# A change to a kernel

A Trainium2 kernel in raw Bass. Each change is traced through the code before it is run; then its result is given, and at the end why.

## The inputs

From the reference program:

~~~python
D_MODEL = 1024
BATCH = 1
SEQ = 512
DEPTH = 2
CHUNK = 64
D_FF = 2816
SSD_WIDTH = D_MODEL // 2
SSD_HEAD_DIM = 64
SSD_HEADS = SSD_WIDTH // SSD_HEAD_DIM
SSD_GROUPS = 2
SSD_STATE = 64
SSD_CONV = 4
SSD_CONV_DIM = SSD_WIDTH + 2 * SSD_GROUPS * SSD_STATE
HG_WIDTH = D_MODEL - SSD_WIDTH
HG_HEADS = 8
HG_VAL_HEAD = HG_WIDTH // HG_HEADS
HG_KEY_HEAD = 64
HG_KEY_DIM = HG_HEADS * HG_KEY_HEAD
HG_CHUNK = 16
D_MIX = SSD_WIDTH + HG_WIDTH
D_PROJ = SSD_WIDTH + SSD_CONV_DIM + SSD_HEADS + 2 * HG_KEY_DIM + 2 * HG_WIDTH
NORM_EPS = 1e-6
kernel_name = "hymba_ssd_hgrn2_macaron_trunk"
_drawn_inputs = setup_inputs
def setup_inputs(seed: int = 0) -> dict:
    key = jax.random.key(seed)
    ks = jax.random.split(key, 24)
    f32 = jnp.float32
    def nrm(k, shape, fan_in):
        return jax.random.normal(k, shape, f32) * (fan_in ** -0.5)
    def gain(k, shape):
        return 1.0 + 0.05 * jax.random.normal(k, shape, f32)
    u = jax.random.uniform(ks[11], (DEPTH, SSD_HEADS), f32)
    dt0 = jnp.exp(u * (jnp.log(0.1) - jnp.log(0.001)) + jnp.log(0.001))
    dt_bias = dt0 + jnp.log(-jnp.expm1(-dt0))
    return {
        "x": jax.random.normal(ks[0], (BATCH, SEQ, D_MODEL), f32),
        "ffn1_norm": gain(ks[1], (DEPTH, D_MODEL)),
        "ffn1_w_gate": nrm(ks[2], (DEPTH, D_MODEL, D_FF), D_MODEL),
        "ffn1_w_up": nrm(ks[3], (DEPTH, D_MODEL, D_FF), D_MODEL),
        "ffn1_w_down": nrm(ks[4], (DEPTH, D_FF, D_MODEL), D_FF),
        "mix_norm": gain(ks[5], (DEPTH, D_MODEL)),
        "w_in": nrm(ks[6], (DEPTH, D_MODEL, D_PROJ), D_MODEL),
        "ssd_conv_w": nrm(ks[7], (DEPTH, SSD_CONV, SSD_CONV_DIM), SSD_CONV),
        "ssd_conv_b": 0.02 * jax.random.normal(ks[8], (DEPTH, SSD_CONV_DIM), f32),
        "ssd_dt_bias": dt_bias,
        "ssd_a_log": jnp.log(jax.random.uniform(ks[9], (DEPTH, SSD_HEADS), f32, 1.0, 16.0)),
        "ssd_d": gain(ks[10], (DEPTH, SSD_HEADS)),
        "ssd_norm_w": gain(ks[12], (DEPTH, SSD_WIDTH)),
        "hg_lb_logits": 0.5 * jax.random.normal(ks[13], (DEPTH, HG_KEY_DIM), f32),
        "hg_norm_w": gain(ks[14], (DEPTH, HG_VAL_HEAD)),
        "w_out": nrm(ks[15], (DEPTH, D_MIX, D_MODEL), D_MIX),
        "ffn2_norm": gain(ks[16], (DEPTH, D_MODEL)),
        "ffn2_w_gate": nrm(ks[17], (DEPTH, D_MODEL, D_FF), D_MODEL),
        "ffn2_w_up": nrm(ks[18], (DEPTH, D_MODEL, D_FF), D_MODEL),
        "ffn2_w_down": nrm(ks[19], (DEPTH, D_FF, D_MODEL), D_FF),
        "final_norm": gain(ks[20], (D_MODEL,)),
    }
def setup_inputs(seed=0):
    import zlib
    import numpy as np
    out = dict(_drawn_inputs(seed))
    spreads = {}
    factors = {'ssd_conv_b': 2.851}
    for name, (base, spread) in spreads.items():
        noise = np.random.default_rng([zlib.crc32(name.encode()), seed]).standard_normal(out[name].shape)
        drawn = base * np.exp(spread * noise) if base else spread * noise
        out[name] = __import__('jax').numpy.asarray(drawn.astype(out[name].dtype))
    for name, factor in factors.items():
        out[name] = (out[name] * factor).astype(out[name].dtype)
    return out
~~~

## The kernel

This version passes the check below. Parts that the changes do not touch are left out, as marked.

~~~python
import numpy as np
import concourse.bass as bass
from concourse import mybir
from concourse.alu_op_type import AluOpType as ALU
from contextlib import ExitStack
F32 = mybir.dt.float32
F32R = mybir.dt.float32r
I32 = mybir.dt.int32
ACT = mybir.ActivationFunctionType
AX = mybir.AxisListType
P = 128
DEPTH = 2
T = 512
TC = T // P
D = 1024
KD = D // P
# ... lines 17 to 25 left out
EPS = 1e-6
# ... lines 27 to 38 left out
AT = {kp: n for n, kp in enumerate(PROJ)}
# ... lines 40 to 45 left out
for _n, (_kind, _) in enumerate(PROJ):
# ... lines 47 to 49 left out
def mix_row(n, k0=0):
    if n < 0:
        return VALUES_AFTER + 1 + k0 // 2
# ... lines 53 to 59 left out
LAST_BLOCK = {n: MIX0 + i for i, (n, _, _) in enumerate(PBLOCKS)}
# ... lines 61 to 63 left out
CW = WN + 3 * KD
CB = CW + 6 * 4
# ... lines 66 to 69 left out
NEGA = DTB + 8
NIN = NEGA + 8
LB = NIN
OLB = LB + NP
NCOL = OLB + NP
CONV_B, CONV_C = 4, 5
# ... lines 76 to 84 stand in the diff
        self.sem, self.per, self.first = sem, per, before + credit + 1
    def upto(self, l, k):
        return l * self.per + (k + self.first)
class Steps:
    def __init__(self, eng, sem):
        self.eng, self.sem, self.base, self.n = eng, sem, 0, 0
    def did(self, ins):
        ins.then_inc(self.sem, 1)
        self.n += 1
    def settle(self):
        self.eng.wait_ge(self.sem, self.base + self.n)
def trunk_kernel(nc, x_cols, cols, first_norm, logits, lead, up1, dn1, mix, dt_in, up2, dn2, out):
    ctx = ExitStack()
    with ctx:
        def sb(name, shape, dt=F32, at=ctx):
            return at.enter_context(nc.sbuf_tensor(name, shape, dt))
        def ev(name, per=0, before=0, credit=0):
            return Event(ctx.enter_context(nc.semaphore(name)), per, before, credit)
        par = sb("par", [P, NCOL])
        par_all = sb("par_all", [P, DEPTH, NCOL])
        first = sb("first", [P, KD])
        lg = sb("lg", [P, DEPTH, NP])
        lt = sb("lt", [P, 3, NP])
        lp = sb("lp", [P, DEPTH, NP])
        spare = sb("spare", [1, 1])
        rt = sb("rt", [P, TC])
        rh = sb("rh", [P, TC * 8])
        rg = sb("rg", [P, TC])
        headsum = sb("headsum", [P, NP * 8])
        dtw = sb("dtw", [P, KD, 8])
        sel = sb("sel", [P, 8])
        ones = sb("ones", [P, 1])
        pick2 = sb("pick2", [40, 8], F32R)
        ROW = 4 * T
        gap = -((nc.sbuf_base + 31) // 32 * 32) % ROW // 4
        if gap:
            sb("pad", [P, gap])
        assert nc.sbuf_base % ROW == 0, nc.sbuf_base
        hhi = sb("hhi", [P, KD, T], F32R)
        hlo = sb("hlo", [P, KD, T], F32R)
# ... lines 125 to 127 left out
        arena = sb("arena", [P, REGION // 4])
        raw = sb("raw", [P, NS, BW])
        whi = sb("whi", [P, NS, BW], F32R)
        wlo = sb("wlo", [P, NS, BW], F32R)
        x = sb("x", [P, KD, T])
        r = sb("r", [P, T])
        acbs = sb("acbs", [40, T], F32R)
        acc = sb("acc", [P, T])
        sq = sb("sq", [P, T])
# ... lines 137 to 143 stand in the diff
            assert start + kib * 1024 + 4 * int(np.prod(shape[1:])) <= REGION, name
            return nc.alloc_sbuf_tensor_at(name, shape, dt, offset=base + start + int(kib * 1024))
        ahi = place("ahi", [P, NJ, T], 0, F32R)
        alo = place("alo", [P, NJ, T], 44, F32R)
        stage = place("stage", [P, TC, D], 0)
        sq8 = place("sq8", [P, KD, T], 72)
# ... lines 150 to 164 left out
        e1 = [put(f"e1_{i}", [P, T], kib) for i, kib in enumerate((12, 50))]
        e2 = [put(f"e2_{i}", [P, T], kib) for i, kib in enumerate((14, 52))]
        e4 = [put(f"e4_{i}", [P, T], kib) for i, kib in enumerate((16, 54))]
        kdt = put("kdt", [P, TC, P], 20)
        w1 = [put(f"w1_{i}", [P, T], kib) for i, kib in enumerate((18, 56))]
# ... lines 170 to 173 left out
        e3 = [put(f"e3_{i}", [P, T], kib) for i, kib in enumerate((42, 60))]
# ... lines 175 to 197 left out
        ohi = put("ohi", [P, NP, T], 4, F32R)
        olo = [put(f"olo{p}", [P, T], kib, F32R) for p, kib in enumerate((40, 2, 60, 58))]
        eh = u2
        ps = ctx.enter_context(nc.psum_tensor("ps", [P, 8, T], F32))
        def bank(i):
# ... lines 203 to 208 stand in the diff
        loaded = ev("loaded")
        gain_in = ev("gain_in")
        x_in = [ev(f"x_in{m}") for m in range(KD)]
        lead_in = [ev(f"lead_in{q}") for q in range(NS)]
        lead_high = ev("lead_high")
# ... lines 214 to 220 left out
        par_set = ev("par_set", 1)
        lg_max = ev("lg_max")
        lg_exp = ev("lg_exp")
        x_tile = ev("x_tile", 3 * KD, credit=2)
        x_high = ev("x_high", 3 * KD, KD)
# ... lines 226 to 231 stand in the diff
        g_out = ev("g_out", 2 * NJ, credit=2)
        u_out = ev("u_out", 2 * NJ, credit=2)
        silu_g = ev("silu_g", 2 * NJ)
        hid = ev("hid", 2 * NJ)
        hid_high = ev("hid_high", 2 * NJ)
        hid_low = ev("hid_low", 2 * NJ)
        dve_step = ctx.enter_context(nc.semaphore("dve_step"))
# ... lines 239 to 312 left out
        out_turned = ev("out_turned")
# ... lines 314 to 317 left out
        def _(sp):
# ... lines 319 to 323 left out
            with sp.Fori(0, DEPTH) as l:
                def load(w, q, dst, src):
                    sp.wait_ge(split.sem, split.upto(l, w - NS))
                    sp.dma_start(dst, src).then_inc(full[q].sem, 16)
                def ffn(wb, up, dn, i0):
# ... lines 329 to 331 left out
                    for m in range(KD):
                        for s, (j0, j1) in enumerate(DN_PIECES):
# ... lines 334 to 336 left out
                for i, (n, k0, k1) in enumerate(PBLOCKS):
                    w = MIX0 + i
                    if n < 0:
                        load(w, w % NS, raw[:, w % NS, :], mix[l, mix_row(n, k0)])
                    else:
                        load(w, w % NS, raw[:, w % NS, 0:(k1 - k0) * P],
                             mix[l, mix_row(n), :, k0 * P:k1 * P])
# ... lines 344 to 349 left out
                sp.wait_ge(dt_w.sem, dt_w.upto(l, 0))
# ... lines 351 to 358 left out
        def _(pool):
            def made(ins, n):
                ins.then_inc(consts.sem, 1)
                pool.wait_ge(consts.sem, n)
            made(pool.memset(ident[:], 0.0), 1)
            made(pool.affine_select(out=ident[:], in_=ident[:], compare_op=ALU.not_equal, fill=1.0, base=0,
# ... lines 365 to 378 left out
            with pool.Fori(1, DEPTH * W // NS + 1) as i:
# ... lines 380 to 383 left out
        @block.scalar
        def _(act):
            act.dma_start(first[:], first_norm).then_inc(gain_in.sem, 16)
            act.dma_start(par_all[:, :, 0:NIN], cols).then_inc(loaded.sem, 16)
            act.dma_start(lg[:], logits).then_inc(loaded.sem, 16)
            act.dma_start(dtw[:], dt_in[0]).then_inc(dtw_in.sem, 16)
# ... lines 390 to 400 stand in the diff
                q = m % NS
                act.wait_ge(x_in[m].sem, 16)
                act.activation(hhi[:, m, :], x[:, m, :], ACT.Copy, scale=first[:, m:m + 1]).then_inc(x_high.sem, 1)
                if m < NS:
                    act.wait_ge(lead_in[q].sem, 16)
                    act.activation(whi[:, q, 0:LW], raw[:, q, 0:LW], ACT.Copy).then_inc(lead_high.sem, 1)
# ... lines 407 to 410 left out
                if m == NS - 1:
                    act.wait_ge(lg_max.sem, 1)
                    act.activation(lg[:], lg[:], ACT.Exp).then_inc(lg_exp.sem, 1)
                    act.activation(par_all[:, :, NEGA:NEGA + 8], par_all[:, :, NEGA:NEGA + 8], ACT.Exp)\
                       .then_inc(lg_exp.sem, 1)
            with act.Fori(0, DEPTH) as l:
                def hi(w, q=None):
                    q = w % NS if q is None else q
                    act.wait_ge(full[q].sem, 16 * ((w - q) // NS + l * (W // NS)) + 16)
                    act.wait_ge(blk.sem, blk.upto(l, w - NS))
                    act.activation(whi[:, q, :], raw[:, q, :], ACT.Copy).then_inc(high.sem, 1)
                def hi_i(wb, i, q):
                    act.wait_ge(full[q].sem, 16 * (wb // NS + 1) + 16 * i + l * (16 * W // NS))
                    act.wait_ge(blk.sem, blk.upto(l, wb + q - NS) + NS * i)
                    act.activation(whi[:, q, :], raw[:, q, :], ACT.Copy).then_inc(high.sem, 1)
                def ffn(c, wb, k0, gain0):
                    def hidden(i, first):
                        for jj in range(2):
                            k = NJ * c + jj
                            if first:
                                hi_i(wb + NS, i, 2 * jj)
                            act.wait_ge(g_out.sem, g_out.upto(l, k) + 2 * i)
                            act.activation(g2[:, jj, :], g2[:, jj, :], ACT.Silu).then_inc(silu_g.sem, 1)
                            if not first:
                                hi_i(wb + NS, i, 2 * jj)
                            act.wait_ge(hid.sem, hid.upto(l, k) + 2 * i)
                            act.activation(ahi[:, 2 * i + jj, :], u2[:, jj, :], ACT.Copy).then_inc(hid_high.sem, 1)
                            hi_i(wb + NS, i, 2 * jj + 1)
                    hidden(0, True)
                    with act.Fori(1, NJ // 2) as i:
                        hidden(i, False)
                    for m in range(KD):
# ... lines 443 to 449 stand in the diff
                def ready(e, k=0):
                    act.wait_ge(e.sem, e.upto(l, k))
                def do(e, out, in_, f, **kw):
                    act.activation(out, in_, f, **kw).then_inc(e.sem, 1)
                def do_tanh(kind, src):
# ... lines 455 to 459 left out
                def conv_start(t, n):
                    i = {"B": CONV_B, "C": CONV_C}.get(t, t)
                    ready(proj_out, n)
                    do(conv_first, conv_src(t), xr[:, 0:T], ACT.Identity,
                       scale=par[:, CW + 4 * i:CW + 4 * i + 1], bias=par[:, CB + i:CB + i + 1])
# ... lines 465 to 467 left out
                def plain_tanh(kind, p):
                    ready(proj_out, AT[kind, p])
                    do_tanh((kind, p), g2[:, 0, :])
                def hg_exps(p):
                    ready(dist, 2 * p)
                    do(hexp, e2[p % 2][:], e1[p % 2][:], ACT.Exp, scale=-1.0)
                    do(hexp, e1[p % 2][:], e1[p % 2][:], ACT.Exp)
                    do(hexp, e3[p % 2][:], b[:, p, :], ACT.Exp)
                    ready(dist, 2 * p + 1)
                    do(hexp, e4[p % 2][:], e4[p % 2][:], ACT.Exp)
# ... lines 478 to 480 left out
                def values_copy():
                    ready(blk, LAST_BLOCK[-1])
                    for c in range(TC):
                        do(v_tok, vt[:, c, :], bank(4 + c), ACT.Copy, scale=rt[:, c:c + 1])
# ... lines 485 to 493 left out
                def ssd_exps(p):
                    for h in range(2):
# ... lines 496 to 499 left out
                        do(sums_exp, eh[:, h, :], bank(4 + h), ACT.Exp)
                    if p:
                        ready(y_done, p - 1)
                    for h in range(2):
                        k = 2 * p + h
                        for c in range(TC):
                            do(seg, lm[:, h, c * P:(c + 1) * P], in_tiles(bank(4 + h))[:, c, :], ACT.Relu,
                               scale=-1.0, bias=dts[:, 1, c, k:k + 1])
                    for h in range(2):
                        k = 2 * p + h
                        ready(seg, TC * k + TC - 1)
                        do(seg_exp, lm[:, h, :], lm[:, h, :], ACT.Exp, scale=-1.0)
# ... lines 512 to 519 left out
                def gate_log(p):
                    ready(f_gate, p)
                    act.activation(vt[:, p, :], km[:, p, :], ACT.Ln, bias=1.0)
                    do(f_log, b[:, p, :], km[:, p, :], ACT.Ln, scale=par[:, LB + p:LB + p + 1], bias=1.0)
                def gate_inverse(p):
                    ready(f_log, p)
                    do(f_inv, inv[p][:], vt[:, p, :], ACT.Exp, scale=-1.0)
                def chunk_decays():
# ... lines 528 to 530 left out
                    act.activation(dq[:, :, 1:CT], ends(0, CT - 1), ACT.Exp)
                    act.activation(dk[:, :, 0:CT - 1], ends(1, CT), ACT.Exp)
                    act.activation(df[0][:, :, 0:CT // 2 - 1], ends(1, CT // 2), ACT.Exp)
                    act.activation(df[1][:, :, 1:CT // 2], ends(CT // 2, CT - 1), ACT.Exp)
                    act.activation(f2[:, :, 0:CT:4], ends(1, CT, 4), ACT.Exp)
                    do(decay, f2[:, :, 3:CT:4], ends(2, CT, 4), ACT.Exp)
                def keep_up(n):
                    for i, (nn, _, _) in enumerate(PBLOCKS):
                        if nn == n:
                            hi(MIX0 + i + NS)
                for n, (kind, pr) in enumerate(PROJ):
# ... lines 542 to 545 left out
                    if kind == "f":
                        ready(proj_out, n)
                        do(f_exp, km[:, pr, :], g2[:, pr % 2, :], ACT.Exp, scale=-1.0)
# ... lines 549 to 554 left out
                    if n == AT["f", 1]:
                        ready(dt_abs)
                        do(dt_exp, wend[:], wend[:], ACT.Exp)
                    if n in (AT["f", 1], AT["f", 3]):
                        gate_log(pr - 1)
                        if pr == 1:
                            ready(dt_exp)
                            do(dt_log, wend[:], wend[:], ACT.Ln, bias=1.0)
                        gate_log(pr)
                    if n == VALUES_AFTER:
# ... lines 565 to 572 left out
                        do(to_end_exp, wend[:], wend[:], ACT.Exp)
# ... lines 574 to 614 left out
                            ssd_hi(1)
                            ssd_sq(3)
                        hg_hi(pr)
                ssd_hi(2)
                ssd_hi(3)
                for m in range(KD):
# ... lines 621 to 629 stand in the diff
        def _(dve):
            own = Steps(dve, dve_step)
            did, settle = own.did, own.settle
            tt, ts, stt = dve.tensor_tensor, dve.tensor_scalar, dve.scalar_tensor_tensor
            def rsqrt(e, rms, bk, at, n, scale):
                src, minus_half, tmp = (bank(bk)[:, at + i * n:at + i * n + n] for i in range(3))
                did(ts(minus_half, src, -0.5 * scale, -0.5 * EPS, ALU.mult, ALU.add))
                settle()
                did(ts(rms[:].bitcast(I32), minus_half.bitcast(I32), -0.5, MAGIC, ALU.mult, ALU.add))
                for step in range(3):
                    settle()
                    did(tt(tmp, minus_half, rms[:], ALU.mult))
                    settle()
                    did(tt(tmp, tmp, rms[:], ALU.mult))
                    settle()
                    ins = stt(rms[:], tmp, 1.5, rms[:], ALU.add, ALU.mult)
                    if step < 2:
# ... lines 647 to 658 stand in the diff
                stt(hlo[:, m, :], x[:, m, :], gain, hhi[:, m, :].bitcast(F32), ALU.mult, ALU.subtract)\
                    .then_inc(x_low.sem, 1)
            def sum_of_squares(l, k):
                m = k % KD
                dve.wait_ge(x_sq.sem, x_sq.upto(l, k))
                if m == 0:
                    dve.tensor_copy(acc[:], sq[:]).then_inc(x_sum.sem, 1)
                else:
                    dve.wait_ge(x_sum.sem, x_sum.upto(l, k - 1))
                    tt(acc[:], acc[:], sq[:], ALU.add).then_inc(x_sum.sem, 1)
            def norm(l, ph):
                dve.wait_ge(norm_sum.sem, norm_sum.upto(l, ph))
                rsqrt(norm_rms, rt, NORM, 0, TC, 1.0 / D)
            def norm_copy(l, ph):
                dve.wait_ge(norm_spread.sem, norm_spread.upto(l, ph))
                did(dve.tensor_copy(r[:], bank(NORM)))
            for e, n in ((g_out, 2), (u_out, 2), (proj_out, 3), (x_tile, 2), (tanh_used, 2)):
# ... lines 676 to 682 stand in the diff
                settle()
                did(tt(sel[:], sel[:], ident[:, i:i + 8], ALU.add))
            def lead_low(m):
                q, part = m % NS, slice(m // NS * LW, m // NS * LW + LW)
                dve.wait_ge(high.sem if m >= NS else lead_high.sem, q + 1)
                tt(wlo[:, q, part], raw[:, q, part], whi[:, q, part].bitcast(F32), ALU.subtract)\
                    .then_inc(lead_split.sem, 1)
            def first_sum(m):
                dve.wait_ge(x_sq.sem, m + 1)
                if m == 1:
                    tt(acc[:], sq8[:, 0, :], sq8[:, 1, :], ALU.add).then_inc(x_sum.sem, 1)
                elif m:
                    dve.wait_ge(x_sum.sem, m)
                    tt(acc[:], acc[:], sq8[:, m, :], ALU.add).then_inc(x_sum.sem, 1)
            dve.sem_inc(x_sum.sem, 1)
            for m in range(KD):
                low_part(0, m - KD, first[:, m:m + 1])
                lead_low(m)
                if m == 1:
                    dve.wait_ge(loaded.sem, 32)
                    did(tt(lt[:, 0, :], lg[:, 0, :], lg[:, 1, :], ALU.max))
                    settle()
                    tt(lg[:], lg[:], lt[:, 0:1, :].to_broadcast([P, DEPTH, NP]), ALU.subtract)\
# ... lines 706 to 710 left out
            with dve.Fori(0, DEPTH) as l:
                own.base, own.n = l * DVE_STEPS + ahead, 0
                dve.wait_ge(dve_step, own.base)
                dve.wait_ge(x_low.sem, x_low.upto(l, -1))
                dve.wait_ge(lg_exp.sem, 2)
                dve.tensor_copy(par[:, 0:NIN], par_all[:, l, 0:NIN]).then_inc(par_set.sem, 1)
                dve.wait_ge(par_set.sem, par_set.upto(l, 0))
                def ready(e, k=0):
                    dve.wait_ge(e.sem, e.upto(l, k))
                def made(e, ins):
                    ins.then_inc(e.sem, 1)
                def alone():
                    settle()
                    did(dve.memset(spare[:], 0.0))
                def col(c):
                    return par[:, c:c + 1]
                def gate_bounds():
                    did(ts(par[:, CW:SN], par[:, CW:SN], 0.5, None, ALU.mult))
                    did(ts(par[:, NEGA:NEGA + 8], par[:, NEGA:NEGA + 8], -1.0, None, ALU.mult))
                    did(tt(lt[:, 0, :], lg[:, 0, :], lg[:, 1, :], ALU.add))
                    settle()
                    did(dve.reciprocal(lt[:, 1, :], lt[:, 0, :]))
                    settle()
                    did(tt(lp[:], lg[:], lt[:, 1:2, :].to_broadcast([P, DEPTH, NP]), ALU.mult))
                    settle()
                    did(tt(lt[:, 2, :], lp[:, 0, :], lp[:, 1, :], ALU.add))
                    did(tt(par_all[:, 0, LB:LB + NP], lp[:, 0, :], lp[:, 0, :], ALU.subtract))
                    settle()
                    did(tt(par_all[:, 1, LB:LB + NP], lt[:, 2, :], lp[:, 0, :], ALU.subtract))
                    settle()
                    did(dve.tensor_copy(par[:, LB:LB + NP], par_all[:, l, LB:LB + NP]))
                    did(ts(par[:, OLB:OLB + NP], par_all[:, l, LB:LB + NP], -1.0, 1.0, ALU.mult, ALU.add))
                def ffn(c, wb, k0, gain0):
# ... lines 744 to 746 left out
                    with dve.Fori(0, NJ // 2) as i:
                        for jj in range(2):
                            k = NJ * c + jj
                            dve.wait_ge(blk.sem, blk.upto(l, wb + 2 * jj) + NS * i)
                            made(g_out, tt(g2[:, jj, :], bank(jj), r[:], ALU.mult))
                            dve.wait_ge(blk.sem, blk.upto(l, wb + 2 * jj + 1) + NS * i)
                            made(u_out, tt(u2[:, jj, :], bank(2 + jj), r[:], ALU.mult))
                            dve.wait_ge(u_out.sem, u_out.upto(l, k) + 2 * i)
                            dve.wait_ge(silu_g.sem, silu_g.upto(l, k) + 2 * i)
                            made(hid, tt(u2[:, jj, :], g2[:, jj, :], u2[:, jj, :], ALU.mult))
                            dve.wait_ge(hid_high.sem, hid_high.upto(l, k) + 2 * i)
                            made(hid_low, tt(alo[:, 2 * i + jj, :], u2[:, jj, :],
# ... lines 759 to 769 stand in the diff
                settle()
                dve.wait_ge(dtw_in.sem, dtw_in.upto(l, 15))
                made(dt_w, tt(wg[:, :, 0:8], dtw[:], par[:, WN:WN + KD].unsqueeze(2).to_broadcast([P, KD, 8]),
                              ALU.mult))
                norm(l, 1)
                def evac(n):
# ... lines 776 to 778 left out
                    if kind == "f":
                        made(proj_out, tt(g2[:, p % 2, :], src, r[:], ALU.mult))
                    elif kind in ("B", "C", "xs"):
                        made(proj_out, tt(xr[:, 3:T + 3], src, r[:], ALU.mult))
                    else:
# ... lines 784 to 786 left out
                        made(proj_out, stt(g2[:, 0, :], src, 0.5, r[:], ALU.mult, ALU.mult))
                def silu(kind, half, dst, e=None):
                    i = TANHS.index(kind)
                    ready(tanh, i)
                    made(tanh_used, stt(dst, th[:, i % 2, :], 1.0, half, ALU.add, ALU.mult))
                def gate_bound(p):
                    ready(f_exp, p)
                    made(f_gate, ts(km[:, p, :], km[:, p, :], BIG, None, ALU.min))
                def log_gate(p):
                    ready(f_log, p)
                    did(tt(b[:, p, :], b[:, p, :], vt[:, p, :], ALU.subtract))
                    settle()
                    made(f_sum, dve.tensor_tensor_scan(b[:, p, :], keep16[:], b[:, p, :], 0.0,
                                                       ALU.mult, ALU.add))
# ... lines 801 to 807 left out
                def dt_first():
                    ready(dt_tokens)
                    did(tt(dts[:, 0], in_heads(0), rt[:].unsqueeze(2).to_broadcast([P, TC, 8]), ALU.mult))
                    settle()
                    did(tt(dts[:, 0], dts[:, 0], each_tile(par[:, DTB:DTB + 8]), ALU.add))
                    settle()
                    made(dt_abs, stt(wend[:], dts[:, 0], -1.0, dts[:, 0], ALU.mult, ALU.min))
                def dt_rest():
                    ready(dt_log)
                    did(stt(dts[:, 0], dts[:, 0], 0.0, wend[:], ALU.max, ALU.add))
                    settle()
                    made(dt_made, tt(dts[:, 1], dts[:, 0], each_tile(par[:, NEGA:NEGA + 8]), ALU.mult))
                def dt_out():
# ... lines 821 to 823 left out
                    settle()
                    made(dt_tok, tt(ahl[:, :, 32:40], in_heads(1), ahl[:, :, 0:8].bitcast(F32), ALU.subtract))
                def convolve(t):
                    dst = {"B": bf[:], "C": cf[:]}[t] if isinstance(t, str) else xs[:, t % 2, :]
                    i = {"B": CONV_B, "C": CONV_C}.get(t, t)
                    ready(conv_first, CONVS.index(t))
                    for k in range(1, 4):
                        if k > 1:
                            settle()
                        ins = stt(dst, xr[:, k:T + k], col(CW + 4 * i + k), dst, ALU.mult, ALU.add)
                        if k < 3:
                            did(ins)
                        else:
                            made(conv, ins)
                    ready(conv, CONVS.index(t))
                def conv_out(t):
                    dst = {"B": bf[:], "C": cf[:]}[t] if isinstance(t, str) else xs[:, t % 2, :]
                    silu(("cv", t), dst, dst)
# ... lines 842 to 857 left out
                def hg_k(p):
                    ready(hexp, 4 * p)
                    made(key_mul, stt(e2[p % 2][:], km[:, p, :], col(OLB + p), e2[p % 2][:], ALU.mult, ALU.mult))
                    ready(hexp, 4 * p + 3)
                    made(key_mul, stt(e4[p % 2][:], km[:, p, :], col(OLB + p), e4[p % 2][:], ALU.mult, ALU.mult))
                def q_silu(p):
                    ready(proj_out, AT["q", p])
                    silu(("q", p), g2[:, 0, :], g2[:, 1, :])
                def hg_q(p):
                    ready(tanh_used, TANHS.index(("q", p)))
                    ready(hexp, 4 * p + 1)
                    made(query_mul, tt(e1[p % 2][:], g2[:, 1, :], e1[p % 2][:], ALU.mult))
                    ready(hexp, 4 * p + 2)
                    made(query_mul, tt(e3[p % 2][:], g2[:, 1, :], e3[p % 2][:], ALU.mult))
                def hg_tables():
# ... lines 873 to 875 left out
                    def products(dst, decays, firsts):
                        did(dve.tensor_tensor_scan(dst, decays, firsts, 0.0, ALU.mult, ALU.add))
# ... lines 878 to 881 left out
                    settle()
# ... lines 883 to 885 left out
                def times(p, dst, src, table, cs, js, j=CT):
# ... lines 887 to 890 left out
                    made(level, tt(by_chunk(dst, j)[:, cs, js, :], by_chunk(src, j)[:, cs, js, :],
# ... lines 892 to 916 left out
                def hg_states(p):
                    ready(contrib, p)
                    did(dve.tensor_copy(hs[:, 0, :], bank(3)[:, 0:HALF]))
                    for c in range(1, TC - 1):
                        settle()
                        ins = stt(hs[:, c, :], hs[:, c - 1, :], dtile[:, TC * p + c:TC * p + c + 1],
# ... lines 923 to 960 left out
                def ssd_states(p):
# ... lines 962 to 965 left out
                    for c in range(2, TC):
                        for h in range(2):
# ... lines 968 to 970 left out
                            ins = stt(st[gg, c, hh], st[gg, c - 1, hh], eh[gg, h, c * P - P + P - 1:c * P - P + P],
# ... lines 972 to 977 left out
                def ssd_gate(p):
# ... lines 979 to 981 left out
                    did(stt(y2[:, p % 3, :], xs[:, p % 2, :], col(DC + p), bank(7), ALU.mult, ALU.add))
                    settle()
                    made(y_gated, tt(y2[:, p % 3, :], y2[:, p % 3, :], zs[:, p % 2, :], ALU.mult))
                def group_rsqrt(g):
                    ready(group_sum, g)
                    rsqrt(group_norm, rg, 6, GROUP0, TC, 1.0 / (SSD_W // 2))
                def ssd_norm(p):
                    ready(group_spread, p // 2)
                    made(ssd_y, stt(y2[:, p % 3, :], y2[:, p % 3, :], col(SN + p), bank(7), ALU.mult, ALU.mult))
# ... lines 991 to 993 left out
                def hg_norm(p, bk):
                    ready(head_spread, p)
                    made(head_used, stt(b[:, p, :], b[:, p, :], col(HN), bank(bk), ALU.mult, ALU.mult))
# ... lines 997 to 1011 left out
                did(ts(first8[:], keep16[:, 0:2 * NP * TC * CT:2], -1.0, 1.0, ALU.mult, ALU.add))
                did(ts(first4[:], keep16[:, 0:4 * NP * TC * CT // 2:4], -1.0, 1.0, ALU.mult, ALU.add))
                norm_copy(l, 1)
                settle()
                for n, (kind, pr) in enumerate(PROJ):
# ... lines 1017 to 1036 left out
                    if n == AT["q", 0]:
# ... lines 1038 to 1040 left out
                        settle()
# ... lines 1042 to 1062 left out
                    if n == AT["g", 0]:
                        ready(proj_out, n)
                        silu(("g", 0), g2[:, 0, :], gs[:, 0, :])
                        cb_mask()
                    if kind == "xs":
# ... lines 1068 to 1074 left out
                        if pr == 1:
                            ready(head_sum)
                            rsqrt(head_norm, rh, 7, 0, TC * 8, 1.0 / HALF)
# ... lines 1078 to 1084 left out
                    if kind == "z":
# ... lines 1086 to 1089 left out
                        silu(("z", pr), g2[:, 0, :], zs[:, pr % 2, :])
# ... lines 1091 to 1093 left out
                    if n == AT["g", 1]:
                        ssd_states(3)
                        ready(proj_out, n)
                        silu(("g", 1), g2[:, 0, :], gs[:, 1, :])
# ... lines 1098 to 1103 left out
                    if n == AT["g", 2]:
                        ready(proj_out, n)
                        silu(("g", 2), g2[:, 0, :], gs[:, 0, :])
# ... lines 1107 to 1111 left out
                silu(("g", 3), g2[:, 0, :], gs[:, 1, :])
# ... lines 1113 to 1118 left out
                ssd_lo(3)
                for m in range(KD):
                    def mixed(m):
                        ready(blk, OUT0 + m)
                        return stt(x[:, m, :], bank(MIXED[m]), 1.0, x[:, m, :], ALU.mult, ALU.add)
                    residual(l, KD + m, col(WN + KD + m), mixed)
# ... lines 1125 to 1135 stand in the diff
        def _(pe):
            mm = pe.matmul
            pe.wait_ge(consts.sem, 10)
            def products(dst, q, piece, moving, start, stop):
                s = slice(piece * P, piece * P + P)
                mh, ml = moving
                mm(dst, whi[:, q, s], mh, start=start, stop=False)
                mm(dst, whi[:, q, s], ml, start=False, stop=False)
                return mm(dst, wlo[:, q, s], mh, start=False, stop=stop)
            def norm_products(l, ph):
                pe.wait_ge(x_sum.sem, x_sum.upto(l, KD * ph - 1))
                for c in range(TC):
                    last = mm(bank(NORM)[:, c:c + 1], acc[:, c * P:(c + 1) * P], ones[:, 0:1],
                              start=True, stop=True)
                last.then_inc(norm_sum.sem, 1)
            def spread(e, dst, rms):
                for c in range(TC):
                    last = mm(dst[:, c * P:(c + 1) * P], rms[:, c:c + 1].to_broadcast([P, P]), ident[:],
                              start=True, stop=True)
                last.then_inc(e.sem, 1)
            def norm_spreads(l, ph):
                pe.wait_ge(norm_rms.sem, norm_rms.upto(l, ph))
                spread(norm_spread, bank(NORM), rt)
            def h_tile(k):
                return hhi[:, k, :], hlo[:, k, :]
            with pe.Fori(0, DEPTH) as l:
                def ready(e, k=0):
                    pe.wait_ge(e.sem, e.upto(l, k))
                def norm_steps(ph, n, k):
                    if n == 0 and k in (0, KD - 1):
                        ready(x_low, KD * ph - KD + (KD - 2 if k == 0 else KD - 1))
                    if (n, k) == (0, 5):
                        norm_products(l, ph)
                    if (n, k) == (1, 3):
                        norm_spreads(l, ph)
                def ffn(c, wb):
                    ph = 2 * c
                    def begin(i, q):
                        jj, kind = q // 2, q % 2
                        free = (g_out, u_out)[kind]
                        pe.wait_ge(free.sem, free.upto(l, NJ * c + jj - 2) + 2 * i)
                        pe.wait_ge(split.sem, split.upto(l, wb + q) + NS * i)
                    def begin_lead(q):
                        jj, kind = q // 2, q % 2
                        free = (g_out, u_out)[kind]
                        pe.wait_ge(free.sem, free.upto(l, NJ * c + jj - 2))
# ... lines 1182 to 1185 left out
                    def up_staggered():
                        for step in range(KD + NS - 1):
                            for q in range(NS):
                                k = step - q
                                if k == 0:
                                    if c == 0:
                                        begin_lead(q)
                                    else:
                                        begin(0, q)
                                        if q in (1, 2):
                                            ready(x_tile, KD + MIXED.index(3 - q))
                                if c == 0 and k == KD // 2:
                                    ready(split, wb + q)
                                if q == 0 and k < KD:
                                    ready(x_low, KD * ph - KD + k)
# ... lines 1201 to 1204 left out
                            if step == KD - 2:
                                norm_products(l, ph)
# ... lines 1207 to 1217 left out
                    with pe.Fori(0, 2) as i:
                        for mm4 in range(4):
                            pe.wait_ge(x_tile.sem, x_tile.upto(l, KD * ph + mm4 - 2) + 4 * i)
                            for s, (j0, j1) in enumerate(DN_PIECES):
                                w = wb + UP_BLOCKS + 3 * mm4 + s
                                ready(hid_low, NJ * c + j1 - 1)
                                pe.wait_ge(split.sem, split.upto(l, w) + 12 * i)
# ... lines 1225 to 1231 left out
                def values(i, w):
                    q = w % NS
                    for c in range(TC):
                        for kk in range(2):
                            k = 2 * i + kk
                            rows = slice(kk * T, kk * T + T)
                            mm(bank(4 + c), hhi[:, k, cols_of(c)], whi[:, q, rows], start=k == 0, stop=False)
                            mm(bank(4 + c), hlo[:, k, cols_of(c)], whi[:, q, rows], start=False, stop=False)
                            last = mm(bank(4 + c), hhi[:, k, cols_of(c)], wlo[:, q, rows],
                                      start=False, stop=k == KD - 1)
                    last.then_inc(blk.sem, 1)
                def dt_products():
                    ready(dt_w)
                    for k in range(KD):
                        g = 32 * (k % 4)
                        last = mm(bank(7)[g:g + 32, :], wg[:, k, :], x[:, k, :], start=k < 4, stop=k >= 4)
                    last.then_inc(dt_raw.sem, 1)
                def dt_select():
                    ready(dt_copied)
                    for c in range(TC):
                        last = mm(bank(3)[:, c * 8:c * 8 + 8], dtq[:, cols_of(c)], sel[:], start=True, stop=True)
                    last.then_inc(dt_tokens.sem, 1)
                def dt_cumulate():
                    ready(dt_made)
                    mm(bank(3)[:, TC * 8:2 * TC * 8], causal[:], dts[:, 1].rearrange("p c h -> p (c h)"),
                       start=True, stop=True).then_inc(dt_sums.sem, 1)
                def chunk_ends():
                    ready(dt_tok)
                    mm(bank(3)[:, 2 * TC * 8:3 * TC * 8], ident[:, P - 1:P].to_broadcast([P, P]),
                       dts[:, 1].rearrange("p c h -> p (c h)"), start=True, stop=True).then_inc(last_sums.sem, 1)
                def sums_turn():
                    ready(to_end)
                    for c in range(TC):
                        last = mm(bank(3)[0:40, cols_of(c)], ahl[:, c, :].bitcast(F32), ident[:], start=True, stop=True)
                    last.then_inc(acb_turned.sem, 1)
                def b_turn():
                    ready(tanh_used, TANHS.index(("cv", "B")))
                    for c in range(TC):
                        last = pe.transpose(bank(4)[:, cols_of(c)], bf[:, cols_of(c)], ident[:])
                    last.then_inc(b_turned.sem, 1)
                def cb_products():
                    ready(tanh_used, TANHS.index(("cv", "C")))
                    ready(score_masked, 5)
                    for c in range(TC):
                        for g in range(2):
                            gg = slice(HALF * g, HALF * g + HALF)
                            last = mm(bank(5 + g)[:, cols_of(c)], bf[gg, cols_of(c)], cf[gg, cols_of(c)],
# ... lines 1279 to 1373 left out
                def ssd_contribs(p):
# ... lines 1375 to 1380 left out
                    for c in range(TC - 1):
                        last = mm(bank(6)[gg, cols_of(c)], bt[:, c, gg], xde[:, c, :], start=True, stop=True)
                    last.then_inc(s_contrib.sem, 1)
                def ssd_outs(p):
# ... lines 1385 to 1393 left out
                    for c in range(TC):
                        for h in range(2):
                            hh = slice(HALF * h, HALF * h + HALF)
                            mm(bank(7)[hh, cols_of(c)], xdt[:, c, hh], lm[:, h, cols_of(c)],
                               start=c == 0, stop=False, skip_group_check=True)
                    for c in range(1, TC):
                        for h in range(2):
                            hh = slice(HALF * h, HALF * h + HALF)
                            last = mm(bank(7)[hh, cols_of(c)], st[gg, c, hh], cx[gg, h, cols_of(c)],
                                      start=False, stop=c == TC - 1, skip_group_check=True)
                    last.then_inc(y_done.sem, 1)
                def head_sums():
                    ready(o_out, 2 * NP - 1)
                    for c in range(TC):
                        for p in range(NP):
                            last = mm(bank(7)[:, 8 * c:8 * c + 8], km[:, p, cols_of(c)], headsum[:, 8 * p:8 * p + 8],
                                      start=p == 0, stop=p == NP - 1)
                    last.then_inc(head_sum.sem, 1)
                def head_spreads(p, bk):
# ... lines 1413 to 1416 left out
                    for c in range(TC):
                        for h in range(2):
                            k = 8 * c + 2 * p + h
                            last = mm(bank(bk)[HALF * h:HALF * h + HALF, cols_of(c)],
                                      rh[:, k:k + 1].to_broadcast([P, HALF]), ident[:], start=True, stop=True)
                    last.then_inc(head_spread.sem, 1)
                def group_sums(g):
                    ready(y_sq, 2 * g + 1)
                    ready(s_state, 2 * g + 1)
                    for c in range(TC):
                        dst = bank(6)[:, GROUP0 + c:GROUP0 + c + 1]
                        mm(dst, sq[:, cols_of(c)], ones[:, 0:1], start=True, stop=False)
                        last = mm(dst, sqb[:, cols_of(c)], ones[:, 0:1], start=False, stop=True)
# ... lines 1430 to 1434 left out
                for i, (n, k0, k1) in enumerate(PBLOCKS):
                    w = MIX0 + i
                    ready(split, w)
                    if n < 0:
                        values(k0 // 2, w)
                        if k0 == 0:
                            chunk_ends()
                        if k0 == 4:
# ... lines 1443 to 1446 left out
                    if k0 == 0:
                        ready(proj_out, n - 3)
                    for k in range(k0, k1):
# ... lines 1450 to 1456 left out
                        last = products(bank(n % 3), w % NS, k - k0, h_tile(k), k == 0, k == KD - 1)
# ... lines 1458 to 1519 left out
                    out_products(m, LATE).then_inc(blk.sem, 1)
                for m in range(4, KD):
                    ready(split, OUT0 + m)
                    if m < 6:
                        ready(x_tile, KD + m - 4)
# ... lines 1525 to 1543 stand in the diff
    a = {k: np.asarray(v) for k, v in inputs.items()}
    def tile_cols(v):
        return np.moveaxis(v.reshape(*v.shape[:-1], -1, P), -1, -2)
    def k_major(w, j0, n):
        w = w[:, :, j0:j0 + n]
        return w.reshape(w.shape[0], -1, P, n).transpose(0, 2, 1, 3)
# ... lines 1550 to 1552 left out
    def up(gate, up_):
        t = np.stack([col_tiles(gate), col_tiles(up_)], axis=2)
        return np.ascontiguousarray(t.reshape(DEPTH, UP_BLOCKS, P, BW))
    def rows8(v):
        return np.broadcast_to(v[:, None, :], (DEPTH, P, 8))
    following = np.concatenate([a["ffn1_norm"][1:], a["final_norm"][None]])
    cols = np.concatenate([
        tile_cols(a["mix_norm"]), tile_cols(a["ffn2_norm"]), tile_cols(following),
        a["ssd_conv_w"].reshape(DEPTH, 4, 6, P).transpose(0, 3, 2, 1).reshape(DEPTH, P, 24),
# ... lines 1562 to 1571 left out
    blocks = [k_major(w_in, starts[kind] + P * p, P).reshape(DEPTH, P, BW) for kind, p in PROJ]
    values = k_major(w_in, starts["i"], 4 * P)
    blocks[VALUES_AFTER + 1:VALUES_AFTER + 1] = [values[:, :, 2 * i:2 * i + 2].reshape(DEPTH, P, BW) for i in range(VALUES)]
# ... lines 1575 to 1591 left out
~~~

## The check

Each version is built for the chip and then run in the instruction-level simulator with its race detector on. The run must end, and the outputs must be finite and agree with the reference within bounds. A version can fail by a data race, a semaphore race, a deadlock, NaN or inf, wrong values, a read of memory that it has not written, or a refusal by the build. The simulator fills memory that was never written with NaN and refuses most reads of bytes that still belong to an earlier tile.

## Change 1, to the kernel above

~~~diff
--- before.py
+++ after.py
@@ -76,9 +76,10 @@
 LW = BW // 2
 OUT_PIECES = [(half, c) for half in range(2) for c in range(TC)]
 OUT_BANKS = (0, 1, 2, 3, 4, 5, 7, 6)
+OUT_FRONT, OUT_BACK = (1, 2, 5, 7), (3, 4, 6, 8)
 TANHS = ([("q", 0), ("q", 1), ("cv", "B"), ("q", 2), ("cv", "C"), ("q", 3), ("g", 0)]
          + [x for p in range(NP) for x in (("cv", p), ("z", p))] + [("g", 1), ("g", 2), ("g", 3)])
-DVE_STEPS = 152
+DVE_STEPS = 160
 CONVS = ["B", "C", 0, 1, 2, 3]
 class Event:
     def __init__(self, sem, per=0, before=0, credit=0):
@@ -137,7 +138,6 @@
         g2 = sb("g2", [P, 2, T])
         u2 = sb("u2", [P, 2, T])
         ident = sb("ident", [P, P])
-        identr = sb("identr", [P, P], F32R)
         causal = sb("causal", [P, P])
         keep16 = sb("keep16", [P, T])
         def place(name, shape, kib, dt=F32, start=0):
@@ -203,6 +203,8 @@
             return ps[:, i, :]
         def in_tiles(ap):
             return ap.rearrange("p (c t) -> p c t", c=TC)
+        def gain_diag(m):
+            return g2[:].rearrange("p a t -> p (a t)")[:, m * P:m * P + P]
         DOWN, NORM = 4, 6
         MIXED = (4, 5, 1, 2, 4, 5, 7, 6)
         GROUP0 = (TC - 1) * P
@@ -226,6 +228,9 @@
         x_low = ev("x_low", 3 * KD, KD)
         x_sq = ev("x_sq", 3 * KD, KD)
         x_sum = ev("x_sum", 3 * KD, KD)
+        diag = ev("diag", 1)
+        last_log = ev("last_log")
+        last_exp = ev("last_exp")
         norm_sum = ev("norm_sum", 3)
         norm_rms = ev("norm_rms", 3)
         norm_spread = ev("norm_spread", 3)
@@ -390,11 +395,14 @@
             def squares(l, k):
                 act.wait_ge(x_sum.sem, x_sum.upto(l, k - 1))
                 act.activation(sq[:], x[:, k % KD, :], ACT.Square).then_inc(x_sq.sem, 1)
-            def residual(l, k, gain):
+            def residual(l, k, gain, sum_first=False):
                 m = k % KD
                 act.wait_ge(x_tile.sem, x_tile.upto(l, k))
+                if sum_first:
+                    squares(l, k)
                 act.activation(hhi[:, m, :], x[:, m, :], ACT.Copy, scale=gain).then_inc(x_high.sem, 1)
-                squares(l, k)
+                if not sum_first:
+                    squares(l, k)
             act.preload_act_table_set("exp_and_others")
             act.wait_ge(gain_in.sem, 16)
             for m in range(KD):
@@ -443,7 +451,7 @@
                         w = wb + UP_BLOCKS + 3 * m
                         hi(w + NS)
                         hi(w + 1 + NS)
-                        residual(l, k0 + m, par[:, gain0 + m:gain0 + m + 1])
+                        residual(l, k0 + m, par[:, gain0 + m:gain0 + m + 1], c == 1 and m == KD - 1)
                         hi(w + 2 + NS)
                 act.wait_ge(par_set.sem, par_set.upto(l, 0))
                 ffn(0, 0, 0, WN)
@@ -621,9 +629,15 @@
                     hi(OUT0 + m + NS)
                     residual(l, KD + m, par[:, WN + KD + m:WN + KD + m + 1])
                 ffn(1, FFN2, 2 * KD, WN + 2 * KD)
+            act.preload_act_table_set("natural_log_exp_and_others")
+            act.wait_ge(norm_sum.sem, norm_sum.upto(DEPTH, 0))
+            act.activation(rt[:], bank(NORM)[:, 0:TC], ACT.Ln, scale=1.0 / D, bias=first[:, 0:1])\
+               .then_inc(last_log.sem, 1)
+            act.wait_ge(last_log.sem, 1)
+            act.activation(rt[:], rt[:], ACT.Exp, scale=-0.5).then_inc(last_exp.sem, 1)
             act.wait_ge(norm_rms.sem, norm_rms.upto(DEPTH, 0))
             for c in range(TC):
-                act.wait_ge(out_turned.sem, c + 1)
+                act.wait_ge(out_turned.sem, OUT_FRONT[c])
                 act.activation(stage[:, c, 0:T], bank(OUT_BANKS[c]), ACT.Copy,
                                scale=rt[:, c:c + 1]).then_inc(out_act.sem, 1)
         @block.vector
@@ -647,12 +661,13 @@
                         did(ins)
                     else:
                         ins.then_inc(e.sem, 1)
-            def residual(l, k, gain, update):
+            def residual(l, k, gain, update, sum_first=False):
                 update(k % KD).then_inc(x_tile.sem, 1)
-                low_and_sum(l, k, gain)
-            def low_and_sum(l, k, gain):
+                if sum_first:
+                    sum_of_squares(l, k)
                 low_part(l, k, gain)
-                sum_of_squares(l, k)
+                if not sum_first:
+                    sum_of_squares(l, k)
             def low_part(l, k, gain):
                 m = k % KD
                 dve.wait_ge(x_high.sem, x_high.upto(l, k))
@@ -676,7 +691,6 @@
                 for _ in range(n):
                     dve.sem_inc(e.sem, 1)
             dve.wait_ge(consts.sem, 10)
-            did(dve.tensor_copy(identr[:], ident[:]))
             did(tt(pick2[:], ident[0:40, 0:8], ident[0:40, 32:40], ALU.add))
             did(tt(sel[:], ident[:, 0:8], ident[:, 32:40], ALU.add))
             for i in (64, 96):
@@ -759,11 +773,20 @@
                                              ahi[:, 2 * i + jj, :].bitcast(F32), ALU.subtract))
                     if c == 0:
                         gate_bounds()
+                    else:
+                        did(dve.memset(first[:, 0:1], EPS))
+                        settle()
+                        for m in range(KD):
+                            ins = ts(gain_diag(m), ident[:], col(gain0 + m), None, ALU.mult)
+                            if m < KD - 1:
+                                did(ins)
+                            else:
+                                made(diag, ins)
                     for m in range(KD):
                         def down(m):
                             ready(blk, wb + UP_BLOCKS + 3 * m + 2)
                             return stt(x[:, m, :], bank(DOWN + m % 2), 0.5, x[:, m, :], ALU.mult, ALU.add)
-                        residual(l, k0 + m, col(gain0 + m), down)
+                        residual(l, k0 + m, col(gain0 + m), down, c == 1 and m == KD - 1)
                 ffn(0, 0, 0, WN)
                 did(dve.memset(wg[:].rearrange("p k m -> p (k m)"), 0.0))
                 did(dve.memset(ahl[:].bitcast(F32).rearrange("p c m -> p (c m)"), 0.0))
@@ -1125,11 +1148,19 @@
                 ffn(1, FFN2, 2 * KD, WN + 2 * KD)
                 assert own.n == DVE_STEPS, own.n
             own.base, own.n = ahead + DEPTH * DVE_STEPS, 0
-            dve.wait_ge(norm_sum.sem, norm_sum.upto(DEPTH, 0))
-            rsqrt(norm_rms, rt, NORM, 0, TC, 1.0 / D)
+            dve.wait_ge(last_log.sem, 1)
+            minus_half, tmp = (bank(NORM)[:, i * TC:i * TC + TC] for i in (1, 2))
+            did(ts(minus_half, bank(NORM)[:, 0:TC], -0.5 / D, -0.5 * EPS, ALU.mult, ALU.add))
+            dve.wait_ge(last_exp.sem, 1)
+            settle()
+            did(tt(tmp, minus_half, rt[:], ALU.mult))
+            settle()
+            did(tt(tmp, tmp, rt[:], ALU.mult))
+            settle()
+            stt(rt[:], tmp, 1.5, rt[:], ALU.add, ALU.mult).then_inc(norm_rms.sem, 1)
             dve.wait_ge(norm_rms.sem, norm_rms.upto(DEPTH, 0))
             for c in range(TC):
-                dve.wait_ge(out_turned.sem, TC + c + 1)
+                dve.wait_ge(out_turned.sem, OUT_BACK[c])
                 dve.tensor_scalar(stage[:, c, T:2 * T], bank(OUT_BANKS[TC + c]), rt[:, c:c + 1], None,
                                   ALU.mult).then_inc(out_dve.sem, 1)
         @block.tensor
@@ -1525,19 +1556,27 @@
                     out_products(m, SOON)
                     out_products(m, LATE).then_inc(blk.sem, 1)
                 ffn(1, FFN2)
-            for i, (half, c) in enumerate(OUT_PIECES):
-                if i in (0, TC):
-                    pe.wait_ge(x_low.sem, x_low.upto(DEPTH, half * KD // 2 - KD // 2 - 1))
-                if i == TC:
-                    norm_products(DEPTH, 0)
-                if OUT_BANKS[i] == NORM:
-                    pe.wait_ge(norm_rms.sem, norm_rms.upto(DEPTH, 0))
-                for j in range(KD // 2):
-                    m = half * (KD // 2) + j
-                    dst = bank(OUT_BANKS[i])[:, j * P:(j + 1) * P]
-                    mm(dst, hhi[:, m, c * P:(c + 1) * P], identr[:], start=True, stop=False)
-                    last = mm(dst, hlo[:, m, c * P:(c + 1) * P], identr[:], start=False, stop=True)
-                last.then_inc(out_turned.sem, 1)
+            def turn(i, tiles):
+                half, c = OUT_PIECES[i]
+                for m in tiles:
+                    j = m - half * (KD // 2)
+                    last = mm(bank(OUT_BANKS[i])[:, j * P:(j + 1) * P], x[:, m, c * P:(c + 1) * P], gain_diag(m),
+                              start=True, stop=True)
+                return last
+            FRONT, BACK = range(KD // 2), range(KD // 2, KD)
+            pe.wait_ge(diag.sem, diag.upto(DEPTH - 1, 0))
+            pe.wait_ge(x_tile.sem, x_tile.upto(DEPTH - 1, 3 * KD - 2))
+            for c in range(2):
+                turn(c, FRONT).then_inc(out_turned.sem, 1)
+            turn(TC, BACK[:-1])
+            norm_products(DEPTH, 0)
+            turn(TC, BACK[-1:]).then_inc(out_turned.sem, 1)
+            turn(TC + 1, BACK).then_inc(out_turned.sem, 1)
+            turn(2, FRONT).then_inc(out_turned.sem, 1)
+            turn(TC + 2, BACK).then_inc(out_turned.sem, 1)
+            turn(3, FRONT).then_inc(out_turned.sem, 1)
+            pe.wait_ge(norm_rms.sem, norm_rms.upto(DEPTH, 0))
+            turn(TC + 3, BACK).then_inc(out_turned.sem, 1)
 def kernel(**inputs):
     import concourse.bacc as bacc
     from concourse.bass_utils import run_bass_kernel_spmd
~~~

### Trace

1. Hunks in order.
   - New tables `OUT_FRONT, OUT_BACK`; `DVE_STEPS` goes 152 to 160.
   - SBUF `identr` goes. `gain_diag(m)` views `g2` as 1024 columns, 128 for each m.
   - Events `diag` (per 1), `last_log` and `last_exp` are added.
   - ACT and DVE `residual` gain `sum_first`, set for `c == 1 and m == KD - 1`.
   - The ACT tail gets a table preload, Ln and Exp into `rt`, and `OUT_FRONT` waits.
   - DVE drops the `identr` copy. In `ffn` with c == 1 it writes EPS to `first[:, 0:1]` and eight diagonals to `g2`.
   - The DVE tail becomes one Newton step in bank 6, with `OUT_BACK` waits.
   - The PE tail multiplies `x` by `gain_diag`, in a new order over the eight banks.

2. Step count. The c == 1 branch adds one `did` for the memset and seven for m = 0..6; m = 7 uses `made(diag, ins)`. That is 8, and 152 + 8 = 160, so the assert holds. The prologue loses one `did`. The line that sets `ahead` is left out. If it is taken from `own.n` it follows by itself; the printed use in the loop is `own.base, own.n = l * DVE_STEPS + ahead, 0`. No printed line still reads `identr`.

3. Are the `g2` diagonals safe to write? The last `g2` reader is `made(hid, tt(u2..., g2..., u2...))` for i = 10, jj = 1. DVE then waits on `hid_high`, which ACT raises only after waiting on `hid`, so that read has completed. ACT's Silu on `g2` came before `hid`. Columns: m = 7 covers 896..1023 of 1024. `g2` is its own `sb` tensor, outside the arena. In layer 0 the diagonals are overwritten by layer 1's DVE writes, after the PE has passed through `x_sum` and `blk`. PE reads only after the loop.

4. `diag` count: `first` = 1, so `diag.upto(1, 0)` = 1 + 0 + 1 = 2, which is met by layer 1's increment. Do m = 0..6 lack a wait on PE? They precede m = 7 on the FIFO vector queue, and PE also waits for a later DVE `x_tile` increment. The gain is `col(gain0 + m)` with gain0 = WN + 2·KD. In layer 1 that column is `following[1]`, the final norm.

5. `first[:, 0:1]` as EPS. Early readers are ACT's `x_high` activations and DVE's `low_part(0, m - KD, ...)`. DVE waits for each `x_high`, and both finish long before this memset. `settle()` follows the write. ACT's late read is behind `norm_sum`, which is behind PE's `x_sum` wait, which is behind later DVE work. The name `first` inside ACT's `hidden` is a local parameter, while the tail sits outside it.

6. `sum_first`, k = 23. ACT waits `x_tile`, then `x_sum.upto(l, 22)`, squares, raises `x_sq`, and then makes `hhi`. DVE raises `x_tile`, waits `x_sq`, adds, and then waits `x_high` in `low_part`. ACT's wait for sum 22 is met by DVE's m = 6 trip. No circle forms, and both engines swap at the same m. `sq` is rewritten only after sum 22 has read it. Layer 1's opening wait `x_low.upto(1, -1)` = 24 - 1 + 9 = 32 = 8 + 24 still counts all.

7. PE tail, the `x_tile` wait. `x_tile` has credit 2, so `upto(1, 22)` = 24 + 22 + 3 = 49, that is 47 tiles plus 2 credits: x[6] is final and x[7] may not be. Before `norm_products`, tiles 0..3 and 4..6 are read, never 7. `norm_products(DEPTH, 0)` waits for 48 - 1 + 9 = 56 in `x_sum`, against 8 prologue increments plus 48. The sum of tile 23 follows its square, which follows the x[7] update. So `turn(TC, BACK[-1:])` and `turn(TC + 1, BACK)` read a finished x[7].

8. Banks. The turns use i0→0, i1→1, i4→4, i5→5, i2→2, i6→7, i3→3, i7→6.
   - Banks 0 to 3 last served `g_out` and `u_out` reads, before tile 46.
   - Bank 4 is read by the m = 6 update (4 + 6 % 2 = 4), which is covered by 49.
   - Bank 5 is read by m = 7, possibly still running after 49. PE touches bank 5 only after `x_sum` reaches 56, so that closes.
   - Bank 7 was last read in the mixer.
   - Bank 6 takes the norm sums, after `norm_copy`'s read.

   Is bank 6 shared later? ACT's Ln reads it after `norm_sum` = 7 (6 + 1). DVE touches it only after `dve.wait_ge(last_log.sem, 1)`. ACT's Exp is on SBUF `rt`. PE's i7 waits `norm_rms` = 7, raised by the final `stt`, the last reader of `tmp`. ACT and DVE copies read separate banks, each behind its turn.

9. `out_turned` order: i0 1, i1 2, i4 3, i5 4, i2 5, i6 6, i3 7, i7 8. Front c = 0..3 needs 1, 2, 5, 7; back needs 3, 4, 6, 8. Both tables match. The Trainium skill's TensorE page says matmuls complete in program order, so the counts name the right turns.

10. Values. The matmul gives sum over p of x[p, token]·ident[p, j]·gain[p], which is x·gain in token-major form. Both operands are F32, as in `spread`. Each 128-column piece has start and stop true. By the Trainium skill's PSUM page, a start clears bits rather than data, so earlier pieces in a bank survive, including bank 4's three pieces across `norm_products`.

11. Root. ACT computes exp(-0.5·ln(S/D + EPS)). DVE has h = -0.5(S/D + EPS), then tmp = h·r·r, and (tmp + 1.5)·r is the right Newton form. Hazards: ACT waits `last_log` before its Exp; DVE waits `last_exp` before reading `rt`; `settle()` stands before each dependent step, and bases ahead + 320 + 1, +2, +3 match the three `did`s. Each DVE op has one PSUM tensor input, and its writes are 4-byte. Columns 4..7 and 8..11 are written before being read. The latest prior readers of `rt`, the PE spreads, precede `norm_sum` 7 on PE.

12. Tables and circles. The preloaded set holds exp and ln, and Copy is filler in every set. PE raises `norm_sum` before anything that waits on `norm_rms`, and ACT → DVE → `norm_rms` needs no later PE work. The `stage` copies fall on `ahi` bytes, whose down matmuls finished before tile 23. The output DMA lines are left out, while `out_act` and `out_dve` still rise once per c in the same order.

13. Weighing. No fault was found. The riskiest new access is PE reading x[7] and writing bank 5 with no `x_tile` wait of its own; `norm_products`' wait for `x_sum` = 56 closes it. What remains is the unseen `ahead` line and any hidden use of `identr`. The forecast is a pass.

Verdict before the run: it passes the check (chance of passing: 91 in 100).

### Result

The version passed the check. It also gave the right result on a Trainium2 chip.

## Why change 1 passed

A near version failed with a data race:

~~~text
PsumBankConflict: PSUM bank conflict (core 0): Activation READ(ps) and the earlier DVE WRITE(ps) both use PSUM bank 6, partitions 0-31, and nothing orders them: the earlier instruction is DVE instruction #1208 and engine Activation is only synchronized with DVE instructions through #1206.
[cut]
~~~

From that version to this one:

~~~diff
--- before.py
+++ after.py
@@ -1149,5 +1149,5 @@
                 assert own.n == DVE_STEPS, own.n
             own.base, own.n = ahead + DEPTH * DVE_STEPS, 0
-            dve.wait_ge(norm_sum.sem, norm_sum.upto(DEPTH, 0))
+            dve.wait_ge(last_log.sem, 1)
             minus_half, tmp = (bank(NORM)[:, i * TC:i * TC + TC] for i in (1, 2))
             did(ts(minus_half, bank(NORM)[:, 0:TC], -0.5 / D, -0.5 * EPS, ALU.mult, ALU.add))
~~~

The easiest place to break is PSUM bank 6 in the new tail. ACT's Ln reads `bank(NORM)[:, 0:TC]` after `norm_sum.upto(DEPTH, 0)` = 7. DVE's `ts(minus_half, ...)` reads the same columns and writes columns 4 to 7 of that bank. Disjoint columns do not help: by the Trainium skill's PSUM page, two engines on one bank and quadrant at once collide.

Here DVE first executes `dve.wait_ge(last_log.sem, 1)`, and that increment is attached to the Ln itself, so the read is complete. The wait also covers the sums, since Ln waited for `norm_sum`.

The near version let DVE start on `norm_sum`, the event that also released ACT. Its message reports an Activation read and an earlier DVE write in bank 6 with nothing ordering them. The pair is the Ln and the `minus_half` write: the single differing line is the wait in front of that write, the Ln is ACT's only read of bank 6 in the tail, and the later `tmp` writes stand behind `last_exp`.

The other risks also close. `x_sum` = 56 orders x[7] and bank 5 before the back turns that need them. `diag` = 2 publishes the layer 1 diagonals. `norm_rms` = 7 holds PE's last turn off bank 6. The rule comes from the skill page and the message; this version also ran correctly on the chip.

The trace in hindsight. Step 8 decided it: it quoted `dve.wait_ge(last_log.sem, 1)` as the order between the Ln's read and DVE's use of bank 6, exactly the line missing in the near version. Recounted: 152 + 8 = 160, 49, 56, 32, 7 and the `out_turned` table all hold. Step 13 ranked x[7] and bank 5 as riskiest, while the near run broke at bank 6. Step 2 rested on the left-out `ahead` line and on unseen uses of `identr`, and step 12 on the left-out output DMA; the pass settles these doubts.

To carry over. When a tail computation is split so that ACT and DVE both start from one PE semaphore and touch one PSUM bank, check that one engine waits on the other's completion, even where their columns are disjoint or both only begin by reading.
